# A change to a kernel

A Trainium2 kernel in raw Bass. Each change is traced through the code before it is run; then its result is given, and at the end why.

## The inputs

From the reference program:

~~~python
D_MODEL = 1024
BATCH = 1
SEQ = 2048
DEPTH = 1
N_MIXERS = 4
BLOCK = 128
EPS = 1e-6
SB_HEADS = 16
SB_HEAD_DIM = D_MODEL // SB_HEADS
SB_WIDTH = SB_HEADS * SB_HEAD_DIM
GM_WIDTH = 2 * D_MODEL
GM_CHUNK = 128
GM_GROUPS = 16
CV_WIDTH = 2 * D_MODEL
CV_KERNEL = 31
FX_HEADS = 16
FX_HEAD_DIM = D_MODEL // FX_HEADS
FX_WIDTH = FX_HEADS * FX_HEAD_DIM
kernel_name = "hybrid_sb_gmlp_conv_fox_trunk"
_drawn_inputs = setup_inputs
def setup_inputs(seed: int = 0) -> dict:
    key = jax.random.key(seed)
    ks = iter(jax.random.split(key, 32))
    nA, nB, nC, nD = _layer_counts()
    f32 = jnp.float32
    def nrm(shape, scale):
        return jax.random.normal(next(ks), shape, f32) * scale
    def gain(n, width):
        return 1.0 + nrm((n, width), 0.02)
    d_in = D_MODEL ** -0.5
    return {
        "x": nrm((BATCH, SEQ, D_MODEL), 1.0),
        "a_norm": gain(nA, D_MODEL),
        "a_w_in": nrm((nA, D_MODEL, 4 * SB_WIDTH), d_in),
        "a_w_out": nrm((nA, SB_WIDTH, D_MODEL), SB_WIDTH ** -0.5),
        "b_norm": gain(nB, D_MODEL),
        "b_w_in": nrm((nB, D_MODEL, 3 * GM_WIDTH), d_in),
        "b_v_ln_g": gain(nB, GM_WIDTH),
        "b_v_ln_b": nrm((nB, GM_WIDTH), 0.02),
        "b_w_s": nrm((nB, GM_GROUPS, GM_CHUNK, GM_CHUNK), GM_CHUNK ** -0.5),
        "b_b_s": 1.0 + nrm((nB, GM_GROUPS, GM_CHUNK), 0.1),
        "b_w_out": nrm((nB, GM_WIDTH, D_MODEL), GM_WIDTH ** -0.5),
        "c_norm": gain(nC, D_MODEL),
        "c_w_in": nrm((nC, D_MODEL, 3 * CV_WIDTH), d_in),
        "c_conv_w": nrm((nC, CV_KERNEL, CV_WIDTH), CV_KERNEL ** -0.5),
        "c_conv_b": nrm((nC, CV_WIDTH), 0.02),
        "c_ln_g": gain(nC, CV_WIDTH),
        "c_ln_b": nrm((nC, CV_WIDTH), 0.02),
        "c_w_out": nrm((nC, CV_WIDTH, D_MODEL), CV_WIDTH ** -0.5),
        "d_norm": gain(nD, D_MODEL),
        "d_w_in": nrm((nD, D_MODEL, 4 * FX_WIDTH + FX_HEADS), d_in),
        "d_b_f": 3.0 + nrm((nD, FX_HEADS), 0.5),
        "d_w_out": nrm((nD, FX_WIDTH, D_MODEL), FX_WIDTH ** -0.5),
        "final_norm": 1.0 + nrm((D_MODEL,), 0.02),
    }
def setup_inputs(seed=0):
    import zlib
    import numpy as np
    out = dict(_drawn_inputs(seed))
    spreads = {}
    factors = {'a_norm': 4.658, 'final_norm': 2.825}
    for name, (base, spread) in spreads.items():
        noise = np.random.default_rng([zlib.crc32(name.encode()), seed]).standard_normal(out[name].shape)
        drawn = base * np.exp(spread * noise) if base else spread * noise
        out[name] = __import__('jax').numpy.asarray(drawn.astype(out[name].dtype))
    for name, factor in factors.items():
        out[name] = (out[name] * factor).astype(out[name].dtype)
    return out
~~~

## The kernel

This version passes the check below. Parts that the changes do not touch are left out, as marked.

~~~python
import concourse.bass as bass
from concourse import mybir
from contextlib import ExitStack
F32 = mybir.dt.float32
F32R = mybir.dt.float32r
BF16 = mybir.dt.bfloat16
ALU = mybir.AluOpType
ACT = mybir.ActivationFunctionType
P = 128
S = 2048
D = 1024
H = 16
DH = D // H
KT = D // P
NB = S // P
CH = 512
NC = S // CH
CB = CH // P
EPS = 1e-6
Z_SCALE = DH ** -0.5
HD = D // 2
HH = H // 2
GB = 2
GT = GB * P
SCRATCH = 1024
KB = 1024
AT_IDENT = SCRATCH + 128
AT_HT_HI = AT_IDENT + 512
AT_HT_LO = AT_HT_HI + 64 * KB
BASE = AT_HT_LO + 64 * KB
AT_W = [(BASE + 8 * KB * b, BASE + 8 * KB * b + 4 * KB) for b in range(2)]
# ... lines 32 to 35 left out
AT_DV = BASE + 68 * KB
AT_OST = BASE + 80 * KB
AT_A = BASE + 84 * KB
AT_B = BASE + 86 * KB
AT_MASK = BASE + 88 * KB
AT_VT = BASE + 90 * KB
AT_SMALL = AT_VT + 512
AT_WV = [(BASE, BASE + 16 * KB), (BASE + 32 * KB, BASE + 48 * KB)]
# ... lines 44 to 59 stand in the diff
AT_GT0 = BASE + 32 * KB
AT_M_HI1 = BASE + 40 * KB
AT_M_LO1 = BASE + 48 * KB
AT_XAGAIN = BASE + 56 * KB
AT_NORM_ROW = BASE + 64 * KB
AT_JUNK2 = BASE + 68 * KB
AT_STAT2 = BASE + 70 * KB
def place(nc, name, shape, dt, offset):
    return nc.alloc_sbuf_tensor_at(name, shape, dt, offset=offset)
def as_f32(ap):
    return ap.bitcast(F32)
QPM = 3 * KT
LAST_G = KT - 2
def column_tiles():
    tiles = [("k", 0), ("q", 0), ("k", 1), ("q", 1), ("g", 0)]
    for i in range(2, KT):
        tiles += [("k", i), ("q", i), ("g", i - 1)]
    return tiles + [("g", KT - 1)]
def projection_groups():
    number = {tile: n for n, tile in enumerate(TILES)}
# ... lines 80 to 86 stand in the diff
TILES = column_tiles()
GROUPS = projection_groups()
NT = len(TILES)
NG = len(GROUPS)
GROUP_OF = {(TILES[t][0], TILES[t][1], c): g for g, (t, c) in enumerate(GROUPS)}
FIRST_G = [min(g for g, (t, _) in enumerate(GROUPS) if t == n) for n in range(NT)]
FINAL_G = [max(g for g, (t, _) in enumerate(GROUPS) if t == n) for n in range(NT)]
# ... lines 94 to 99 left out
STEPS = [(h, c, j, r) for h in range(H) for c in range(NC) for j in range(c, NC) for r in range(CB)]
HS = len(STEPS) // H
NS = len(STEPS)
LEAD_SCORES = 9
LEAD_TURN = 2
LEAD_SCAN = 6
# ... lines 106 to 112 stand in the diff
def done_step(g):
    n = -LEAD_SCORES - 1
    while filled(n) < (g + 1) * QPM:
        n += 1
# ... lines 117 to 126 stand in the diff
def sigma_block(m):
    _, c, j, r = STEPS[m]
    return CB - 1 - r if j == c else r
def turn_width(m):
    _, c, j, _ = STEPS[m]
    return (sigma_block(m) + 1) * P if j == c else CH
def chunk_end(m):
    h, c, j, r = STEPS[m]
# ... lines 135 to 150 stand in the diff
        nonlocal count
        ins.then_inc(chain, 1)
        count = count + 1
        dve.wait_ge(chain, count)
    link(nc.vector.reciprocal(recip, root))
    link(nc.vector.tensor_tensor(tmp, recip, recip, ALU.mult))
    link(nc.vector.tensor_tensor(tmp, tmp, mean_sq, ALU.mult))
# ... lines 158 to 164 stand in the diff
            return ctx.enter_context(nc.semaphore(name))
        def sems(name, count):
            return [sem(f"{name}{n}") for n in range(count)]
        ident = place(nc, "ident", [P, P], F32, AT_IDENT)
        hT_hi = place(nc, "hT_hi", [P, NC, KT, CH], F32R, AT_HT_HI)
        hT_lo = place(nc, "hT_lo", [P, NC, KT, CH], F32R, AT_HT_LO)
        wv_hi = [place(nc, f"wv_hi{f}", [P, KT, HD], F32R, AT_WV[f][0]) for f in range(2)]
        wv_lo = [place(nc, f"wv_lo{f}", [P, KT, HD], F32R, AT_WV[f][1]) for f in range(2)]
        wv_raw = [place(nc, f"wv_raw{f}", [P, KT, HD], F32, AT_WV[f][1]) for f in range(2)]
# ... lines 174 to 187 stand in the diff
        w_raw = [place(nc, f"w_raw{b}", [P, KT, P], F32, AT_W[b][1]) for b in range(2)]
        made_hi = place(nc, "made_hi", [P, CH], F32R, AT_A)
        made_lo = place(nc, "made_lo", [P, CH], F32R, AT_B)
        k_parts = place(nc, "k_parts", [P, S], F32R, AT_Y)
        q_parts = [place(nc, f"q_parts{n}", [P, CH], F32R, AT_X + 4 * KB * n) for n in range(2)]
        q_swapped = [place(nc, f"q_swapped{n}", [P, CH], F32R, AT_X + 4 * KB * n + 2 * KB) for n in range(2)]
        dv_head = place(nc, "dv_head", [P, NB, P], F32R, AT_DV)
# ... lines 195 to 200 left out
        og_hi = place(nc, "first_o_hi", [P, KT, GT], F32, AT_OG_HI)
        og_lo = place(nc, "first_o_lo", [P, KT, GT], F32, AT_OG_LO)
        gate = place(nc, "first_gate", [P, KT, GT], F32, AT_GATE)
# ... lines 204 to 206 left out
        t_ps = [pb(f"turn_ps{n}") for n in range(RT)]
        o_ps = pb("o_ps")
        p_ps = [pb(f"proj_ps{n}") for n in range(RP)]
        row_ps = z_ps + t_ps[:2]
        s_ident = sem("ident_ready")
# ... lines 212 to 217 stand in the diff
        s_sumsq = sem("sum_squares_ready")
        s_mean = sem("mean_square_ready")
# ... lines 220 to 226 stand in the diff
        s_v = sem("v_ready")
# ... lines 228 to 239 stand in the diff
        s_wraw = sems("w_raw_loaded", 2)
        s_whi = sem("w_hi_ready")
        s_wlo = sem("w_lo_ready")
        s_p = sem("projected")
        s_phi = sem("made_hi_ready")
# ... lines 245 to 251 stand in the diff
        s_r = sem("scan_ready")
# ... lines 253 to 255 left out
        s_dvused = sem("dv_chunk_used")
        s_o = sem("o_ready")
        s_ost = sem("o_evacuated")
# ... lines 259 to 274 stand in the diff
                def load_x(s):
# ... lines 276 to 278 left out
                def load_xT(s):
                    if s >= 3:
                        sp.wait_ge(s_hlo, s - 2)
# ... lines 282 to 303 stand in the diff
                    sp.dma_start(w_raw[t % 2][:], w_qkg[column_tile_index(TILES[t])]).then_inc(s_wraw[t % 2], 16)
                def load_k(h, j):
                    sp.wait_ge(s_gst, stores_through(GROUP_OF["k", h // 2, j]))
                    if h:
                        sp.wait_ge(s_z, STEPS.index((h - 1, j, j, CB - 1)) + 1)
                    rows, cols = slice(D + h * DH, D + (h + 1) * DH), slice(j * CH, (j + 1) * CH)
                    sp.dma_start(as_f32(k_parts[0:DH, cols]), qk_hi[rows, cols]).then_inc(s_k[j], 16)
                    sp.dma_start(as_f32(k_parts[DH:P, cols]), qk_lo[rows, cols]).then_inc(s_k[j], 16)
                def load_q(h, c):
                    sp.wait_ge(s_gst, stores_through(GROUP_OF["q", h // 2, c]))
                    before = (h, c - 2) if c >= 2 else (h - 1, c + 2)
                    if before[0] >= 0:
                        sp.wait_ge(s_z, STEPS.index((*before, NC - 1, CB - 1)) + 1)
                    rows, cols = slice(h * DH, (h + 1) * DH), slice(c * CH, (c + 1) * CH)
# ... lines 318 to 330 stand in the diff
                load_wv(0, 0)
# ... lines 332 to 341 left out
                for s in range(4, NB):
                    load_xT(s)
                    if s + 1 < NB:
                        load_x(s + 1)
# ... lines 346 to 383 stand in the diff
                        load_q(0, 1)
                    h, at = (n + HS // 2) // HS, (n + HS // 2) % HS - HS // 2
                    if h < H:
                        if h and at == -20:
                            load_k(h, 0)
                        if h and at == -19:
                            load_k(h, 1)
                        if h and at == -17:
# ... lines 392 to 408 stand in the diff
                            load_q(h, 3)
                    if WO_FROM <= n < WO_FROM + KT:
                        k = n - WO_FROM
# ... lines 412 to 464 stand in the diff
                    pe.wait_ge(s_chain, CHAIN * (s + 1))
                    if s >= len(row_ps):
                        pe.wait_ge(s_scaled, s - len(row_ps) + 1)
                    nc.tensor.transpose(row_ps[s % len(row_ps)][:, 0:P], scale[:, s:s + 1].to_broadcast([P, P]),
# ... lines 469 to 499 left out
                def project(start, stop):
                    for i in range(start, stop):
                        g, n = i // QPM, i % QPM
                        t, c = GROUPS[g]
                        if n == 0:
                            if g == FIRST_G[t]:
                                pe.wait_ge(s_wlo, t + 1)
                            if g < RP:
                                pe.wait_ge(s_vst, 2 * NB - RP + g + 1)
                            else:
                                pe.wait_ge(s_plo, g - RP + 1)
                        k, (a, b) = n // 3, ((w_hi, hT_hi), (w_hi, hT_lo), (w_lo, hT_hi))[n % 3]
                        last = nc.tensor.matmul(p_ps[g % RP][:], a[t % 2][:, k, :], b[:, c, k, :],
                                                start=(n == 0), stop=(n == QPM - 1))
                        if n == QPM - 1:
                            last.then_inc(s_p, 1)
# ... lines 516 to 529 left out
                def turn(m):
# ... lines 531 to 534 left out
                    for t in range(turn_width(m) // P):
                        lo = t * P if j == c else 0
                        last = nc.tensor.transpose(t_ps[m % RT][:, t * P:(t + 1) * P],
                                                   u_t[unit][t][:, r * P - lo:(r + 1) * P - lo], ident[:])
                    last.then_inc(s_t, 1)
                def weigh(m):
# ... lines 541 to 547 stand in the diff
                    pe.wait_ge(s_lo, m + 1)
                    weights = dv_head[:, j * CB + sigma_block(m), :]
                    nc.tensor.matmul(o_ps[:, 0:w], weights, rt_hi[m % RT][:, 0:w], start=begin, stop=False)
                    last = nc.tensor.matmul(o_ps[:, 0:w], weights, rt_lo[m % RT][:, 0:w], start=False, stop=end)
                    if end:
# ... lines 553 to 564 stand in the diff
                    if inside(n + LEAD_TURN):
                        if n + LEAD_TURN == RT - 1:
                            pe.wait_ge(s_vT, 1)
# ... lines 568 to 572 left out
            def _(act):
# ... lines 574 to 581 left out
                def h_hi(s):
                    c, tok = block_of(s)
                    act.wait_ge(s_scaled, s + 1)
# ... lines 585 to 591 stand in the diff
                    if v >= 2:
# ... lines 593 to 605 stand in the diff
                    act.wait_ge(s_p, g + 1)
                    if g:
                        act.wait_ge(s_gst, stores_through(g - 1))
                    if kind == "g":
                        nc.scalar.activation(as_f32(made_hi[:]), p_ps[g % RP][:], ACT.Sigmoid).then_inc(s_phi, 1)
# ... lines 611 to 632 left out
                def empty(e):
                    act.wait_ge(s_o, e + 1)
                    if e >= RO:
                        act.wait_ge(s_oout[e % RO], 32 * (e // RO))
                    nc.scalar.activation(o_st[e % RO][:], o_ps[:], ACT.Copy).then_inc(s_ost, 1)
                def store_o(e):
                    h, c = e // NC, e % NC
                    rows, cols = slice(h * DH, (h + 1) * DH), slice(c * CH, (c + 1) * CH)
# ... lines 641 to 650 stand in the diff
                h_hi(1)
# ... lines 652 to 654 left out
                root(2)
# ... lines 656 to 693 stand in the diff
                        empty(ended)
                    if inside(n + LEAD_SCORES):
                        stick(n + LEAD_SCORES)
# ... lines 697 to 702 left out
                    for g in GROUPS_DONE[n]:
# ... lines 704 to 709 stand in the diff
                        nc.scalar.activation(wo_hi[:, k, :], wo_raw[:, k, :], ACT.Copy).then_inc(s_wohi, 1)
            @block.vector
            def _(dve):
                def mean(s):
                    dve.wait_ge(s_sumsq, s + 1)
                    nc.vector.tensor_scalar(stat[:, s, 1:2], stat[:, s, 0:1], 1.0 / D, EPS, ALU.mult, ALU.add).then_inc(s_mean, 1)
                def chain(s):
# ... lines 717 to 723 stand in the diff
                def h_lo(s):
                    c, tok = block_of(s)
                    dve.wait_ge(s_hhi, s + 1)
                    nc.vector.tensor_tensor(hT_lo[:, c, :, tok], xt[s % 3][:], as_f32(hT_hi[:, c, :, tok]),
# ... lines 728 to 742 stand in the diff
                def made_low(g):
                    kind = TILES[GROUPS[g][0]][0]
                    dve.wait_ge(s_phi, g + 1)
                    if kind == "g":
                        nc.vector.tensor_tensor(as_f32(made_lo[:]), p_ps[g % RP][:], as_f32(made_hi[:]), ALU.mult).then_inc(s_plo, 1)
                    else:
                        nc.vector.tensor_tensor(made_lo[:], p_ps[g % RP][:], as_f32(made_hi[:]), ALU.subtract).then_inc(s_plo, 1)
                def scan(m):
# ... lines 751 to 753 left out
                    if j != c:
# ... lines 755 to 757 left out
                        dve.wait_ge(s_r, m - CB + 1)
                    dve.wait_ge(s_u, m + 1)
                    nc.vector.tensor_tensor_scan(u, u, other, start, ALU.mult, op).then_inc(s_r, 1)
                def lo(m):
                    w = turn_width(m)
# ... lines 763 to 768 stand in the diff
# ... lines 769 to 783 left out
                for s in range(2, NB):
# ... lines 785 to 788 left out
                    if s + 3 < NB:
# ... lines 790 to 808 stand in the diff
                    for g in GROUPS_DONE.get(n - 2, []):
                        made_low(g)
                    if inside(n + LEAD_SCAN):
                        scan(n + LEAD_SCAN)
                    if inside(n):
# ... lines 814 to 819 stand in the diff
                        nc.vector.tensor_tensor(wo_lo[:, k, :], wo_raw[:, k, :], as_f32(wo_hi[:, k, :]), ALU.subtract).then_inc(s_wolo, 1)
def output(nc, x, final_norm, o_hi, o_lo, g_dram, out, wo_hi, wo_lo, vT, s_oout, s_gst, first_hi, first_lo, gate1, s_gate1):
    with ExitStack() as ctx:
        def sem(name):
            return ctx.enter_context(nc.semaphore(name))
# ... lines 825 to 831 left out
        xt = place(nc, "x_again", [P, GB, D], F32, AT_XAGAIN)
# ... lines 833 to 835 left out
        yp = [[[ctx.enter_context(nc.psum_tensor(f"y_ps{p}{b}{f}", [P, CH], F32)) for f in range(2)]
               for b in range(GB)] for p in range(2)]
        s_norm = sem("final_norm_loaded")
# ... lines 839 to 841 left out
        s_gated = sem("gated")
# ... lines 843 to 866 left out
        with nc.Block() as block:
# ... lines 868 to 987 left out
            def _(act):
# ... lines 989 to 1021 left out
                for f in range(2):
                    cols = slice(f * CH, (f + 1) * CH)
                    act.wait_ge(s_out, n + 1 + f)
                    act.dma_start(out[n * P:(n + 1) * P, cols], xt[:, b, cols]).then_inc(s_stored[b] if f == 0 else s_last, 16)
# ... lines 1026 to 1036 stand in the diff
        def sem(name):
            return ctx.enter_context(nc.semaphore(name))
        vT = place(nc, "v_first_T", [P, KT, NB], F32, AT_VT)
        wo_hi = place(nc, "wo_hi", [P, KT, D], F32R, AT_WO_HI)
        wo_lo = place(nc, "wo_lo", [P, KT, D], F32R, AT_WO_LO)
        first_hi = place(nc, "gated_hi0", [P, KT, GT], F32R, AT_FIRST_HI)
        first_lo = place(nc, "gated_lo0", [P, KT, GT], F32R, AT_FIRST_LO)
        gate1 = place(nc, "gate1", [P, KT, GT], F32, AT_GATE1)
# ... lines 1045 to 1051 stand in the diff
    import numpy as np
# ... lines 1053 to 1055 left out
    w_v = w_in[:, 2 * D:3 * D].reshape(KT, P, D // CH, CH).transpose(2, 1, 0, 3)
    w_qkg = np.concatenate([w_in[:, :2 * D], w_in[:, 3 * D:]], axis=1).reshape(KT, P, 3 * KT, P).transpose(2, 1, 0, 3)
# ... lines 1058 to 1073 left out
~~~

## The check

Each version is built for the chip and then run in the instruction-level simulator with its race detector on. The run must end, and the outputs must be finite and agree with the reference within bounds. A version can fail by a data race, a semaphore race, a deadlock, NaN or inf, wrong values, a read of memory that it has not written, or a refusal by the build. The simulator fills memory that was never written with NaN and refuses most reads of bytes that still belong to an earlier tile.

## Change 1, to the kernel above

~~~diff
--- before.py
+++ after.py
@@ -44,16 +44,16 @@
 AT_XT = [BASE + 64 * KB, BASE + 68 * KB, BASE + 72 * KB]
 AT_XROW = [BASE + 76 * KB, BASE + 84 * KB]
 AT_VST = AT_OST
-AT_UNIT = [BASE + 16 * KB, BASE + 24 * KB, BASE + 64 * KB, BASE + 72 * KB]
-AT_JUNK = BASE + 91 * KB
+AT_JUNK = BASE + 92 * KB
 AT_VFIRST = AT_U + 16 * KB
+AT_PAIR = BASE + 76 * KB
 AT_WO_HI = AT_HT_HI
 AT_WO_LO = AT_HT_LO
-AT_FIRST_HI = AT_HT_HI + 32 * KB
-AT_FIRST_LO = AT_HT_HI + 40 * KB
-AT_OG_HI = AT_HT_HI + 48 * KB
-AT_OG_LO = AT_HT_HI + 56 * KB
+AT_OG_HI = AT_HT_HI + 32 * KB
+AT_OG_LO = AT_HT_HI + 40 * KB
 AT_GATE = AT_HT_LO + 32 * KB
+AT_FIRST_HI = AT_OG_LO
+AT_FIRST_LO = AT_GATE
 AT_GATE1 = AT_HT_LO + 40 * KB
 AT_OA = BASE
 AT_OB = BASE + 16 * KB
@@ -80,7 +80,8 @@
     order = []
     for i in range(KT):
         k, q = number["k", i], number["q", i]
-        order += [(k, 0), (q, 0), (k, 1), (k, 2), (k, 3), (q, 1), (q, 2), (q, 3)]
+        order += [(k, 0), (q, 0), (k, 1)] if i == 0 else [(k, 0), (k, 1), (q, 0)]
+        order += [(k, 2), (k, 3), (q, 1), (q, 2), (q, 3)]
         if 0 < i < KT - 1:
             order += [(number["g", i - 1], c) for c in range(NC)]
     return order + [(number["g", i], c) for c in range(NC) for i in (LAST_G, KT - 1)]
@@ -106,7 +107,7 @@
 RU, RZ, RT, RO, RP = 3, 2, 3, 2, 2
 BEFORE = 4
 LEAD_FILL = 6
-FILL_NUM, FILL_DEN = 18, 5
+FILL_NUM, FILL_DEN = 171, 50
 def filled(n):
     made = BEFORE * QPM + LEAD_FILL * min(n + 1 + LEAD_SCORES, LEAD_SCORES)
     return min(made + max(n + 1, 0) * FILL_NUM // FILL_DEN, NG * QPM)
@@ -117,10 +118,18 @@
     return n
 DONE = [done_step(g) for g in range(NG)]
 LOAD_W = {DONE[FINAL_G[t - 2]] + 1: t for t in range(2, NT)}
-HI_W = {n + 2: t for n, t in LOAD_W.items()}
-LO_W = {n + 4: t for n, t in LOAD_W.items()}
+HI_W = {n + 5: t for n, t in LOAD_W.items()}
+LO_W = {n + 7: t for n, t in LOAD_W.items()}
 GROUPS_DONE = {n: [g for g in range(BEFORE, NG) if DONE[g] == n] for n in range(-LEAD_SCORES, NS + 8)}
 WO_FROM = DONE[GROUP_OF["g", KT - 1, 1]] + 1
+def each_head(offsets):
+    return {max(HS * h + at, -LEAD_SCORES): (h, j) for h in range(H) for j, at in enumerate(offsets) if h or j > 1}
+PAIR_LOAD = each_head((-17, -14, -10, -3))
+PAIR_DIF = each_head((-14, -11, -7, 0))
+PAIR_HI = each_head((-12, -9, -5, 2))
+PAIR_LO = each_head((-10, -7, -3, 4))
+FIRST_FROM = max(DONE[GROUP_OF["g", KT - 1, 2]] + 1, NS - HS + 4 * CB + 3)
+FIRST_PARTS = 4
 def score_cols(m):
     _, c, j, r = STEPS[m]
     return r * P if j == c else 0
@@ -135,16 +144,6 @@
     return NC * h + c if j == NC - 1 and r == CB - 1 else None
 def inside(m):
     return 0 <= m < NS
-def unit_steps():
-    steps = []
-    for s in range(NB, 2 * NB + 3):
-        units = [(0, s - NB)] if s < 2 * NB else []
-        steps.append(units + ([(1, s - NB - 3)] if s >= NB + 3 else []))
-    return steps
-UNIT_STEPS = unit_steps()
-UNITS = [u for units in UNIT_STEPS for u in units]
-RV = 4
-UNIT_NUMBER = {u: e for e, u in enumerate(UNITS)}
 CHAIN = 5
 def rms_chain(nc, dve, chain, count, mean_sq, root, recip, tmp):
     def link(ins):
@@ -158,7 +157,7 @@
     link(nc.vector.tensor_scalar(tmp, tmp, -0.5, 1.5, ALU.mult, ALU.add))
     link(nc.vector.tensor_tensor(recip, recip, tmp, ALU.mult))
     return count
-def values_and_attention(nc, x, xT, a_norm, w_v, w_qkg, w_out, v_dram, qk_hi, qk_lo, g_dram, dv_dram, o_hi, o_lo,
+def values_and_attention(nc, x, xT, a_norm, w_v, w_qkg, w_out, v_dram, qk_hi, qk_lo, g_dram, o_hi, o_lo,
                          wo_hi, wo_lo, vT, s_oout, s_gst, first_hi, first_lo, gate1, s_gate1):
     with ExitStack() as ctx:
         def sem(name):
@@ -174,14 +173,13 @@
         xt = [place(nc, f"x_T{n}", [P, KT, P], F32, at) for n, at in enumerate(AT_XT)]
         xrow = [place(nc, f"x_rows{n}", [P, D], F32, at) for n, at in enumerate(AT_XROW)]
         vst = [place(nc, f"v_stage{n}", [P, HD], F32, AT_VST + 2 * KB * n) for n in range(2)]
-        va = [place(nc, f"v_here{n}", [P, HD], F32, at) for n, at in enumerate(AT_UNIT)]
-        vb = [place(nc, f"v_next{n}", [P, HD], F32, at + 2 * KB) for n, at in enumerate(AT_UNIT)]
-        dvp = [place(nc, f"dv_parts{n}", [P, HH, 2, DH], F32R, at + 4 * KB) for n, at in enumerate(AT_UNIT)]
+        va = [place(nc, f"v_here{n}", [P, CB, DH], F32, AT_PAIR + 2 * KB * n) for n in range(2)]
+        vb = [place(nc, f"v_next{n}", [P, CB, DH], F32, AT_PAIR + 2 * KB * n + KB) for n in range(2)]
         junk = place(nc, "square_junk", [P, D], BF16, AT_JUNK)
         norm_col = place(nc, "a_norm_col", [P, KT], F32, AT_SMALL)
         stat = place(nc, "stat", [P, NB, 4], F32, AT_SMALL + 32)
         scale = place(nc, "token_scale", [P, NB], F32, AT_SMALL + 32 + 256)
-        zeros = place(nc, "zeros", [DH // 2, D // (DH // 2)], F32, AT_SMALL + 352)
+        zeros = place(nc, "zeros", [H, DH], F32, AT_SMALL + 352)
         v_first = place(nc, "v_first_rows", [NB, D], F32, AT_VFIRST)
         w_hi = [place(nc, f"w_hi{b}", [P, KT, P], F32R, AT_W[b][0]) for b in range(2)]
         w_lo = [place(nc, f"w_lo{b}", [P, KT, P], F32R, AT_W[b][1]) for b in range(2)]
@@ -212,6 +210,7 @@
         s_norm = sem("norm_col_loaded")
         s_x = sems("x_loaded", 2)
         s_xT = sems("xT_loaded", 3)
+        s_wnormed = sem("w_raw_times_norm")
         s_wvraw = [sems(f"wv{f}_raw_loaded", 4) for f in range(2)]
         s_wvhi = sem("wv_hi_ready")
         s_wvlo = sem("wv_lo_ready")
@@ -220,7 +219,6 @@
         s_root = sem("root_ready")
         s_chain = sem("rms_chain")
         s_row = sem("scale_turned")
-        s_normed = sem("xT_times_norm")
         s_scaled = sem("xT_scaled")
         s_hhi = sem("hT_hi_ready")
         s_hlo = sem("hT_lo_ready")
@@ -228,12 +226,11 @@
         s_vst = sem("v_evacuated")
         s_vout = sems("v_stored", 2)
         s_zero = sem("zero_row_ready")
-        s_zout = sem("zero_row_stored")
-        s_va = sems("v_pair_loaded", RV)
+        s_vrow = sem("v_first_rows_stored")
+        s_va = sems("v_pair_loaded", 2)
         s_dif = sem("dv_ready")
         s_dhi = sem("dv_hi_ready")
         s_dlo = sem("dv_lo_ready")
-        s_dvout = sems("dv_stored", RV)
         s_vfirst = sem("v_first_loaded")
         s_vturned = sem("v_first_turned")
         s_vT = sem("v_first_ready")
@@ -245,7 +242,6 @@
         s_plo = sem("made_lo_ready")
         s_k = sems("k_chunk_loaded", NC)
         s_q = sems("q_chunk_loaded", 2)
-        s_dv = sems("dv_chunk_loaded", NC)
         s_const = sem("constants_ready")
         s_z = sem("scores_ready")
         s_u = sem("u_ready")
@@ -259,16 +255,24 @@
         s_woraw = sems("w_out_raw_loaded", KT)
         s_wohi = sem("w_out_hi_ready")
         s_wolo = sem("w_out_lo_ready")
-        s_group = sems("first_group_part_loaded", 2)
-        s_gated = sem("first_group_steps")
+        s_group = sem("first_group_loaded")
+        s_gsum = sem("first_group_summed")
+        s_gstart = sem("first_group_started")
+        s_gated = sem("first_group_gated")
+        s_ghi = sem("first_group_hi_ready")
         def block_of(s):
             return s // CB, slice((s % CB) * P, (s % CB + 1) * P)
+        def first_ks(part):
+            return range(part * KT // FIRST_PARTS, (part + 1) * KT // FIRST_PARTS)
         def quarter(q):
             return slice(2 * q, 2 * q + 2)
         def v_stored(eng, v):
             eng.wait_ge(s_vout[v % 2], 16 * (v // 2 + 1))
-        def unit_stored(eng, e):
-            eng.wait_ge(s_dvout[e % RV], 16 * (e // RV + 1))
+        def dv_free(eng, h, j):
+            if h and j < NC - 1:
+                eng.wait_ge(s_dvused, (NC - 1) * (h - 1) + j + 1)
+            if h and j == NC - 1:
+                eng.wait_ge(s_o, NC * h)
         with nc.Block() as block:
             @block.sync
             def _(sp):
@@ -282,22 +286,13 @@
                     sp.dma_start(xt[s % 3][:], xT[s]).then_inc(s_xT[s % 3], 16)
                 def load_wv(f, q):
                     sp.dma_start(wv_raw[f][:, quarter(q), :], w_v[f, :, quarter(q), :]).then_inc(s_wvraw[f][q], 16)
-                def load_unit(e):
-                    f, t = UNITS[e]
-                    v = NB * f + t
-                    cols = slice(f * HD, (f + 1) * HD)
-                    v_stored(sp, v)
-                    if t < NB - 1:
-                        v_stored(sp, v + 1)
-                    if e >= RV:
-                        unit_stored(sp, e - RV)
-                    sp.dma_start(va[e % RV][:], v_dram[t * P:(t + 1) * P, cols]).then_inc(s_va[e % RV], 16)
-                    sp.dma_start(vb[e % RV][:], v_dram[t * P + 1:(t + 1) * P + 1, cols]).then_inc(s_va[e % RV], 16)
-                def store_unit(e):
-                    f, t = UNITS[e]
-                    sp.wait_ge(s_dlo, e + 1)
-                    sp.dma_start(dv_dram[f * HH:(f + 1) * HH, :, t, :].rearrange("h p n -> p h n"),
-                                 as_f32(dvp[e % RV][:]).rearrange("p h a n -> p h (a n)")).then_inc(s_dvout[e % RV], 16)
+                def load_pair(h, j):
+                    d = NC * h + j
+                    if d >= 2:
+                        sp.wait_ge(s_dlo, d - 1)
+                    blocks = slice(j * CB, (j + 1) * CB)
+                    sp.dma_start(va[d % 2][:], v_dram[h, 0:P, blocks, :]).then_inc(s_va[d % 2], 16)
+                    sp.dma_start(vb[d % 2][:], v_dram[h, 1:P + 1, blocks, :]).then_inc(s_va[d % 2], 16)
                 def load_w(t):
                     if t >= 2:
                         sp.wait_ge(s_p, FINAL_G[t - 2] + 1)
@@ -318,13 +313,6 @@
                     for tile, top, bottom in ((q_parts, qk_hi, qk_lo), (q_swapped, qk_lo, qk_hi)):
                         sp.dma_start(as_f32(tile[c % 2][0:DH, :]), top[rows, cols]).then_inc(s_q[c % 2], 16)
                         sp.dma_start(as_f32(tile[c % 2][DH:P, :]), bottom[rows, cols]).then_inc(s_q[c % 2], 16)
-                def load_dv(h, j):
-                    if h and j < NC - 1:
-                        sp.wait_ge(s_dvused, (NC - 1) * (h - 1) + j + 1)
-                    if h and j == NC - 1:
-                        sp.wait_ge(s_o, NC * h)
-                    sp.dma_start(as_f32(dv_head[:, j * CB:(j + 1) * CB, :]),
-                                 dv_dram[h][:, j * CB:(j + 1) * CB, :]).then_inc(s_dv[j], 16)
                 load_x(0)
                 load_xT(0)
                 sp.dma_start(norm_col[:], a_norm).then_inc(s_norm, 16)
@@ -346,38 +334,27 @@
                     if s in (7, 9, 11, 13):
                         load_wv(1, (s - 7) // 2)
                 sp.wait_ge(s_zero, 1)
-                sp.dma_start(v_dram[S, :].rearrange("(a n) -> a n", a=DH // 2), zeros[:]).then_inc(s_zout, 16)
-                sp.wait_ge(s_hlo, NB)
+                sp.dma_start(v_dram[:, P, NB - 1, :], zeros[:]).then_inc(s_vrow, 16)
                 sp.wait_ge(s_v, NB)
                 load_w(0)
                 load_w(1)
-                sp.wait_ge(s_zout, 16)
-                e_load = e_store = 0
-                for units in UNIT_STEPS:
-                    ready = e_load
-                    for _ in units:
-                        load_unit(e_load)
-                        e_load += 1
-                    while e_store < ready:
-                        store_unit(e_store)
-                        e_store += 1
                 sp.wait_ge(s_v, 2 * NB)
-                sp.dma_start(v_first[:], v_dram[0:S, :].rearrange("(b p) n -> b p n", p=P)[:, 0, :]).then_inc(s_vfirst, 16)
-                while e_store < len(UNITS):
-                    store_unit(e_store)
-                    e_store += 1
-                for e in range(len(UNITS) - RV, len(UNITS)):
-                    unit_stored(sp, e)
+                for v in range(2 * NB - 2, 2 * NB):
+                    v_stored(sp, v)
+                sp.wait_ge(s_vrow, 16 * (2 * (NB - 1) + 1))
+                sp.dma_start(v_first[:].rearrange("t (h n) -> t h n", h=H),
+                             v_dram[:, 0, :, :].rearrange("h t n -> t h n")).then_inc(s_vfirst, 16)
+                load_pair(0, 0)
+                load_pair(0, 1)
                 load_k(0, 0)
                 load_q(0, 0)
                 load_k(0, 1)
-                load_dv(0, 0)
                 load_k(0, 2)
-                for j in range(1, NC):
-                    load_dv(0, j)
                 for n in range(-LEAD_SCORES, NS):
                     if n in LOAD_W:
                         load_w(LOAD_W[n])
+                    if n in PAIR_LOAD:
+                        load_pair(*PAIR_LOAD[n])
                     if n == DONE[GROUP_OF["k", 0, 3]] + 3:
                         load_k(0, 3)
                     if n == DONE[GROUP_OF["q", 0, 1]] + 3:
@@ -392,17 +369,9 @@
                             load_k(h, 2)
                         if h and at == -14:
                             load_q(h, 0)
-                        if h and at == -12:
-                            load_dv(h, 0)
-                        if h and at == -11:
-                            load_dv(h, 1)
                         if h and at == -9:
                             load_k(h, 3)
                             load_q(h, 1)
-                        if h and at == -7:
-                            load_dv(h, 2)
-                        if h and at == 1:
-                            load_dv(h, 3)
                         if at == 12:
                             load_q(h, 2)
                         if at == 19:
@@ -412,53 +381,30 @@
                         if k == 0:
                             sp.wait_ge(s_p, GROUP_OF["g", KT - 1, 1] + 1)
                         sp.dma_start(wo_raw[:, k, :], w_out[k * P:(k + 1) * P, :]).then_inc(s_woraw[k], 16)
-                    first_part = NS - HS + 3
-                    if n == first_part:
-                        sp.wait_ge(s_p, NG)
+                    if n == FIRST_FROM:
+                        sp.wait_ge(s_p, GROUP_OF["g", KT - 1, 2] + 1)
                         sp.wait_ge(s_gst, stores_through(GROUP_OF["g", KT - 1, 0]))
+                        sp.wait_ge(s_oout[0], 32 * ((H - 1) * NC // 2 + 1))
+                        sp.wait_ge(s_oout[1], 32 * (H - 1) * NC // 2)
+                        for tile, src in ((og_hi, o_hi), (og_lo, o_lo), (gate, g_dram)):
+                            sp.dma_start(tile[:], src[:, 0:GT].rearrange("(k p) t -> p k t", p=P)).then_inc(s_group, 16)
                         sp.dma_start(gate1[:], g_dram.rearrange("(k p) t -> p k t", p=P)[:, :, GT:2 * GT]).then_inc(s_gate1, 16)
-                        for par in range(2):
-                            sp.wait_ge(s_oout[par], 32 * (H - 2) * NC // 2)
-                    if n == NS - HS + 4 * CB + 3:
-                        sp.wait_ge(s_oout[0], 32 * ((H - 1) * NC // 2 + 1))
-                    if n in (first_part, NS - HS + 4 * CB + 3):
-                        part = int(n > first_part)
-                        k = slice(KT - 1, KT) if part else slice(0, KT - 1)
-                        rows = slice(k.start * P, k.stop * P)
-                        for tile, src in ((gate, g_dram), (og_hi, o_hi), (og_lo, o_lo)):
-                            sp.dma_start(tile[:, k, :], src[rows, 0:GT].rearrange("(k p) t -> p k t", p=P)).then_inc(s_group[part], 16)
             @block.gpsimd
             def _(pool):
                 nc.gpsimd.memset(ident[:], 0.0).then_inc(s_ident, 1)
                 pool.wait_ge(s_ident, 1)
                 nc.gpsimd.affine_select(out=ident[:], in_=ident[:], compare_op=ALU.not_equal, fill=1.0, base=0,
                                         pattern=[[-1, P]], channel_multiplier=1).then_inc(s_ident, 1)
-                pool.wait_ge(s_norm, 16)
-                for s in range(NB):
-                    pool.wait_ge(s_xT[s % 3], 16 * (s // 3 + 1))
-                    for k in range(KT):
-                        last = nc.gpsimd.tensor_scalar(xt[s % 3][:, k, :], xt[s % 3][:, k, :], norm_col[:, k:k + 1], None, ALU.mult)
-                    last.then_inc(s_normed, 1)
                 nc.gpsimd.memset(unbroken[:], 1.0).then_inc(s_const, 1)
                 pool.wait_ge(s_const, 1)
                 nc.gpsimd.affine_select(out=unbroken[:], in_=unbroken[:], compare_op=ALU.is_ge, fill=0.0, base=0,
                                         pattern=[[-1, CH]], channel_multiplier=1).then_inc(s_const, 1)
-                done = 0
-                def link(ins):
-                    nonlocal done
-                    done += 1
-                    ins.then_inc(s_gated, 1)
-                    pool.wait_ge(s_gated, done)
-                pool.wait_ge(s_vT, 1)
-                for part, k in enumerate((slice(0, KT - 1), slice(KT - 1, KT))):
-                    pool.wait_ge(s_group[part], 48)
-                    link(nc.gpsimd.tensor_tensor(og_hi[:, k, :], og_hi[:, k, :], og_lo[:, k, :], ALU.add))
-                    blocks = og_hi[:, k, :].rearrange("p k (b t) -> p k b t", t=P)
-                    start_v = vT[:, k, 0:GB].unsqueeze(3).to_broadcast([P, k.stop - k.start, GB, P])
-                    link(nc.gpsimd.tensor_tensor(blocks, blocks, start_v, ALU.add))
-                    link(nc.gpsimd.tensor_tensor(og_hi[:, k, :], og_hi[:, k, :], gate[:, k, :], ALU.mult))
-                    link(nc.gpsimd.tensor_copy(first_hi[:, k, :], og_hi[:, k, :]))
-                    link(nc.gpsimd.tensor_tensor(first_lo[:, k, :], og_hi[:, k, :], as_f32(first_hi[:, k, :]), ALU.subtract))
+                pool.wait_ge(s_norm, 16)
+                for t in range(NT):
+                    pool.wait_ge(s_wraw[t % 2], 16 * (t // 2 + 1))
+                    for k in range(KT):
+                        last = nc.gpsimd.tensor_scalar(w_raw[t % 2][:, k, :], w_raw[t % 2][:, k, :], norm_col[:, k:k + 1], None, ALU.mult)
+                    last.then_inc(s_wnormed, 1)
             @block.tensor
             def _(pe):
                 def turn_scale(s):
@@ -541,7 +487,7 @@
                     h, c, j, r = STEPS[m]
                     w = turn_width(m)
                     if c == 0 and r == 0:
-                        pe.wait_ge(s_dv[j], 16 * (h + 1))
+                        pe.wait_ge(s_dlo, NC * h + j + 1)
                     begin, end = j == c and r == 0, j == NC - 1 and r == CB - 1
                     if begin and NC * h + c:
                         pe.wait_ge(s_ost, NC * h + c)
@@ -553,12 +499,11 @@
                         last.then_inc(s_o, 1)
                     elif j == c and r == CB - 1:
                         last.then_inc(s_dvused, 1)
-                project(0, 2 * QPM)
+                project(0, filled(-LEAD_SCORES - 1))
                 pe.wait_ge(s_vfirst, 16)
                 for k in range(KT):
                     last = nc.tensor.transpose(t_ps[2][:, k * NB:(k + 1) * NB], v_first[:, k * P:(k + 1) * P], ident[0:NB, 0:NB])
                 last.then_inc(s_vturned, 1)
-                project(2 * QPM, filled(-LEAD_SCORES - 1))
                 for n in range(-LEAD_SCORES, NS):
                     if inside(n + LEAD_SCORES):
                         scores(n + LEAD_SCORES)
@@ -585,7 +530,9 @@
                     nc.scalar.activation(hT_hi[:, c, :, tok], xt[s % 3][:], ACT.Copy).then_inc(s_hhi, 1)
                 def wv_high(f, q):
                     act.wait_ge(s_wvraw[f][q], 16)
-                    nc.scalar.activation(wv_hi[f][:, quarter(q), :], wv_raw[f][:, quarter(q), :], ACT.Copy).then_inc(s_wvhi, 1)
+                    for k in range(2 * q, 2 * q + 2):
+                        last = nc.scalar.activation(wv_hi[f][:, k, :], wv_raw[f][:, k, :], ACT.Copy, scale=norm_col[:, k:k + 1])
+                    last.then_inc(s_wvhi, 1)
                 def empty_v(v):
                     f, t = v // NB, v % NB
                     act.wait_ge(s_v, v + 1)
@@ -593,13 +540,18 @@
                         v_stored(act, v - 2)
                     nc.scalar.activation(vst[v % 2][:], p_ps[v % 2][:], ACT.Copy).then_inc(s_vst, 1)
                     act.wait_ge(s_vst, v + 1)
-                    act.dma_start(v_dram[t * P:(t + 1) * P, f * HD:(f + 1) * HD], vst[v % 2][:]).then_inc(s_vout[v % 2], 16)
-                def dv_hi(e):
-                    act.wait_ge(s_dif, e + 1)
-                    nc.scalar.activation(dvp[e % RV][:, :, 0, :], va[e % RV][:].rearrange("p (h n) -> p h n", h=HH),
-                                         ACT.Copy).then_inc(s_dhi, 1)
+                    heads = slice(f * HH, (f + 1) * HH)
+                    rows = vst[v % 2][:].rearrange("p (h n) -> p h n", h=HH)
+                    act.dma_start(v_dram[heads, 0:P, t, :].rearrange("h p n -> p h n"), rows).then_inc(s_vout[v % 2], 16)
+                    if t:
+                        act.dma_start(v_dram[heads, P:P + 1, t - 1, :].rearrange("h p n -> p h n"), rows[0:1]).then_inc(s_vrow, 16)
+                def dv_hi(h, j):
+                    d = NC * h + j
+                    act.wait_ge(s_dif, d + 1)
+                    dv_free(act, h, j)
+                    nc.scalar.activation(dv_head[:, j * CB:(j + 1) * CB, 0:DH], va[d % 2][:], ACT.Copy).then_inc(s_dhi, 1)
                 def weight_hi(t):
-                    act.wait_ge(s_wraw[t % 2], 16 * (t // 2 + 1))
+                    act.wait_ge(s_wnormed, t + 1)
                     nc.scalar.activation(w_hi[t % 2][:], w_raw[t % 2][:], ACT.Copy).then_inc(s_whi, 1)
                 def made_high(g):
                     kind = TILES[GROUPS[g][0]][0]
@@ -641,10 +593,22 @@
                     act.wait_ge(s_ost, e + 1)
                     act.dma_start(o_hi[rows, cols], o_st[e % RO][0:DH, :]).then_inc(s_oout[e % RO], 16)
                     act.dma_start(o_lo[rows, cols], o_st[e % RO][DH:P, :]).then_inc(s_oout[e % RO], 16)
+                def first_start(part):
+                    act.wait_ge(s_gsum, part + 1)
+                    for k in first_ks(part):
+                        for b in range(GB):
+                            tok = slice(b * P, (b + 1) * P)
+                            last = nc.scalar.activation(og_hi[:, k, tok], og_hi[:, k, tok], ACT.Identity, bias=vT[:, k, b:b + 1])
+                    last.then_inc(s_gstart, 1)
+                def first_high(part):
+                    act.wait_ge(s_gated, part + 1)
+                    k = slice(first_ks(part).start, first_ks(part).stop)
+                    nc.scalar.activation(first_hi[:, k, :], og_hi[:, k, :], ACT.Copy).then_inc(s_ghi, 1)
                 square(0)
                 root(0)
                 square(1)
                 root(1)
+                act.wait_ge(s_norm, 16)
                 wv_high(0, 0)
                 h_hi(0)
                 wv_high(0, 1)
@@ -656,38 +620,32 @@
                 square(3)
                 root(3)
                 square(4)
-                e = 0
-                for s in range(2, 2 * NB + 3):
+                for s in range(2, 2 * NB + 2):
                     if s + 2 < NB:
                         root(s + 2)
                     if s < NB:
                         h_hi(s)
                     if s + 3 < NB:
                         square(s + 3)
-                    if s - 2 < 2 * NB:
-                        empty_v(s - 2)
+                    empty_v(s - 2)
                     if s in (9, 11, 13, 15):
                         wv_high(1, (s - 9) // 2)
-                    if s in (NB + 1, NB + 2):
-                        weight_hi(s - NB - 1)
-                    if NB <= s < 2 * NB + 2:
-                        for _ in UNIT_STEPS[s - NB]:
-                            dv_hi(e)
-                            e += 1
+                    if s in (NB + 3, NB + 5):
+                        weight_hi((s - NB - 3) // 2)
                 made_high(0)
                 store_made(0)
-                dv_hi(e)
                 made_high(1)
                 store_made(1)
-                act.wait_ge(s_vturned, 1)
-                nc.scalar.activation(vT[:].rearrange("p k b -> p (k b)"), t_ps[2][:, 0:KT * NB], ACT.Copy).then_inc(s_vT, 1)
+                dv_hi(0, 0)
+                dv_hi(0, 1)
                 for g in range(2, BEFORE):
                     made_high(g)
                     store_made(g)
-                for e in range(len(UNITS) - RV, len(UNITS)):
-                    unit_stored(act, e)
+                act.wait_ge(s_vturned, 1)
+                nc.scalar.activation(vT[:].rearrange("p k b -> p (k b)"), t_ps[2][:, 0:KT * NB], ACT.Copy).then_inc(s_vT, 1)
                 for v in range(2 * NB - 2, 2 * NB):
                     v_stored(act, v)
+                act.wait_ge(s_vrow, 16 * (2 * (NB - 1) + 1))
                 for n in range(-LEAD_SCORES, NS + 2):
                     ended = chunk_end(n - 1) if inside(n - 1) else None
                     if ended is not None:
@@ -704,6 +662,14 @@
                         made_high(g)
                     if n in HI_W:
                         weight_hi(HI_W[n])
+                    if n in PAIR_HI:
+                        dv_hi(*PAIR_HI[n])
+                    part = (n - FIRST_FROM - 5) // 2
+                    if 0 <= part < FIRST_PARTS and (n - FIRST_FROM) % 2:
+                        first_start(part)
+                    part = (n - FIRST_FROM - 8) // 2
+                    if 0 <= part < FIRST_PARTS and (n - FIRST_FROM) % 2 == 0:
+                        first_high(part)
                     k = (n - WO_FROM - 3) // 3
                     if (n - WO_FROM) % 3 == 0 and 0 <= k < KT:
                         act.wait_ge(s_woraw[k], 16)
@@ -717,7 +683,7 @@
                     dve.wait_ge(s_root, s + 1)
                     rms_chain(nc, dve, s_chain, CHAIN * s, stat[:, s, 1:2], stat[:, s, 2:3], scale[:, s:s + 1], stat[:, s, 3:4])
                 def scaled(s):
-                    dve.wait_ge(s_normed, s + 1)
+                    dve.wait_ge(s_xT[s % 3], 16 * (s // 3 + 1))
                     dve.wait_ge(s_row, s + 1)
                     row = row_ps[s % len(row_ps)][:, 0:P].unsqueeze(1).to_broadcast([P, KT, P])
                     nc.vector.tensor_tensor(xt[s % 3][:], xt[s % 3][:], row, ALU.mult).then_inc(s_scaled, 1)
@@ -728,15 +694,20 @@
                                             ALU.subtract).then_inc(s_hlo, 1)
                 def wv_low(f, q):
                     dve.wait_ge(s_wvhi, 4 * f + q + 1)
-                    nc.vector.tensor_tensor(wv_lo[f][:, quarter(q), :], wv_raw[f][:, quarter(q), :],
-                                            as_f32(wv_hi[f][:, quarter(q), :]), ALU.subtract).then_inc(s_wvlo, 1)
-                def dif(e):
-                    dve.wait_ge(s_va[e % RV], 32 * (e // RV + 1))
-                    nc.vector.tensor_tensor(va[e % RV][:], vb[e % RV][:], va[e % RV][:], ALU.subtract).then_inc(s_dif, 1)
-                def dv_low(e):
-                    dve.wait_ge(s_dhi, e + 1)
-                    nc.vector.tensor_tensor(dvp[e % RV][:, :, 1, :], va[e % RV][:].rearrange("p (h n) -> p h n", h=HH),
-                                            as_f32(dvp[e % RV][:, :, 0, :]), ALU.subtract).then_inc(s_dlo, 1)
+                    for k in range(2 * q, 2 * q + 2):
+                        last = nc.vector.scalar_tensor_tensor(wv_lo[f][:, k, :], wv_raw[f][:, k, :], norm_col[:, k:k + 1],
+                                                              as_f32(wv_hi[f][:, k, :]), ALU.mult, ALU.subtract)
+                    last.then_inc(s_wvlo, 1)
+                def dif(h, j):
+                    d = NC * h + j
+                    dve.wait_ge(s_va[d % 2], 32 * (d // 2 + 1))
+                    nc.vector.tensor_tensor(va[d % 2][:], vb[d % 2][:], va[d % 2][:], ALU.subtract).then_inc(s_dif, 1)
+                def dv_low(h, j):
+                    d = NC * h + j
+                    dve.wait_ge(s_dhi, d + 1)
+                    blocks = slice(j * CB, (j + 1) * CB)
+                    nc.vector.tensor_tensor(dv_head[:, blocks, DH:P], va[d % 2][:], as_f32(dv_head[:, blocks, 0:DH]),
+                                            ALU.subtract).then_inc(s_dlo, 1)
                 def weight_lo(t):
                     dve.wait_ge(s_whi, t + 1)
                     nc.vector.tensor_tensor(w_lo[t % 2][:], w_raw[t % 2][:], as_f32(w_hi[t % 2][:]), ALU.subtract).then_inc(s_wlo, 1)
@@ -763,6 +734,18 @@
                     dve.wait_ge(s_hi, m + 1)
                     nc.vector.tensor_tensor(rt_lo[m % RT][:, 0:w], t_ps[m % RT][:, 0:w],
                                             as_f32(rt_hi[m % RT][:, 0:w]), ALU.subtract).then_inc(s_lo, 1)
+                def first_sum(part):
+                    dve.wait_ge(s_group, 48)
+                    k = slice(first_ks(part).start, first_ks(part).stop)
+                    nc.vector.tensor_tensor(og_hi[:, k, :], og_hi[:, k, :], og_lo[:, k, :], ALU.add).then_inc(s_gsum, 1)
+                def first_gate(part):
+                    dve.wait_ge(s_gstart, part + 1)
+                    k = slice(first_ks(part).start, first_ks(part).stop)
+                    nc.vector.tensor_tensor(og_hi[:, k, :], og_hi[:, k, :], gate[:, k, :], ALU.mult).then_inc(s_gated, 1)
+                def first_low(part):
+                    dve.wait_ge(s_ghi, part + 1)
+                    k = slice(first_ks(part).start, first_ks(part).stop)
+                    nc.vector.tensor_tensor(first_lo[:, k, :], og_hi[:, k, :], as_f32(first_hi[:, k, :]), ALU.subtract)
                 nc.vector.memset(zeros[:], 0.0).then_inc(s_zero, 1)
                 mean(0)
                 chain(0)
@@ -790,19 +773,15 @@
                         mean(s + 3)
                     if s in (9, 11, 13, 15):
                         wv_low(1, (s - 9) // 2)
-                e = 0
-                for s, units in enumerate(UNIT_STEPS[:-1]):
-                    for n in range(len(units)):
-                        dif(e + n)
-                    for n in range(len(units)):
-                        dv_low(e + n)
-                    e += len(units)
-                    if s in (1, 2):
-                        weight_lo(s - 1)
+                weight_lo(0)
+                weight_lo(1)
                 made_low(0)
-                dif(e)
-                dv_low(e)
-                for g in range(1, BEFORE):
+                made_low(1)
+                dif(0, 0)
+                dif(0, 1)
+                dv_low(0, 0)
+                dv_low(0, 1)
+                for g in range(2, BEFORE):
                     made_low(g)
                 dve.wait_ge(s_const, 2)
                 for n in range(-LEAD_SCORES, NS + 2):
@@ -814,6 +793,19 @@
                         lo(n)
                     if n in LO_W:
                         weight_lo(LO_W[n])
+                    if n in PAIR_DIF:
+                        dif(*PAIR_DIF[n])
+                    if n in PAIR_LO:
+                        dv_low(*PAIR_LO[n])
+                    part = (n - FIRST_FROM - 5) // 2
+                    if 0 <= part < FIRST_PARTS and (n - FIRST_FROM) % 2:
+                        first_sum(part)
+                    part = (n - FIRST_FROM - 7) // 2
+                    if 0 <= part < FIRST_PARTS and (n - FIRST_FROM) % 2:
+                        first_gate(part)
+                    part = (n - FIRST_FROM - 9) // 2
+                    if 0 <= part < FIRST_PARTS and (n - FIRST_FROM) % 2:
+                        first_low(part)
                     k = (n - WO_FROM - 6) // 3
                     if (n - WO_FROM) % 3 == 0 and 0 <= k < KT:
                         dve.wait_ge(s_wohi, k + 1)
@@ -1026,11 +1018,10 @@
 def stick_breaking_layer(nc, x, xT, a_norm, w_v, w_qkg, w_out, final_norm, out):
     def scratch(name, shape, dt):
         return nc.dram_tensor(name, shape, dt, kind="Internal").ap()
-    v_dram = scratch("v_rows", [S + 1, D], F32)
+    v_dram = scratch("v_rows", [H, P + 1, NB, DH], F32)
     qk_hi = scratch("qk_hi_cols", [2 * D, S], F32)
     qk_lo = scratch("qk_lo_cols", [2 * D, S], F32)
     g_dram = scratch("gate_cols", [D, S], F32)
-    dv_dram = scratch("dv_parts_dram", [H, P, NB, P], F32)
     o_hi = scratch("o_hi_cols", [D, S], F32)
     o_lo = scratch("o_lo_cols", [D, S], F32)
     with ExitStack() as ctx:
@@ -1045,7 +1036,7 @@
         s_oout = [sem(f"o_stored{n}") for n in range(RO)]
         s_gst = sem("made_stored")
         s_gate1 = sem("gate1_loaded")
-        values_and_attention(nc, x, xT, a_norm, w_v, w_qkg, w_out, v_dram, qk_hi, qk_lo, g_dram, dv_dram, o_hi, o_lo,
+        values_and_attention(nc, x, xT, a_norm, w_v, w_qkg, w_out, v_dram, qk_hi, qk_lo, g_dram, o_hi, o_lo,
                              wo_hi, wo_lo, vT, s_oout, s_gst, first_hi, first_lo, gate1, s_gate1)
         output(nc, x, final_norm, o_hi, o_lo, g_dram, out, wo_hi, wo_lo, vT, s_oout, s_gst, first_hi, first_lo, gate1, s_gate1)
 def kernel(**inputs):
~~~

### Trace

1. Hunks in order.
- Addresses: `AT_UNIT` goes. `AT_JUNK` moves to BASE+92 KB, `AT_PAIR` is new at BASE+76 KB, and `og_hi`/`og_lo`/`gate` sit in hT chunk 2. `first_hi` takes over `og_lo`'s bytes and `first_lo` takes over `gate`'s.
- Schedule: group order k0,k1,q0 for i>0, fill rate 171/50, `HI_W`/`LO_W` later, `PAIR_*` maps, `FIRST_FROM`. `UNIT_STEPS` goes.
- Tiles: small `va`/`vb` pairs replace units, and `zeros` becomes [16,64].
- Semaphores: `s_wnormed`, `s_vrow`, `s_gsum`, `s_gstart`, `s_ghi` are added. `s_normed`, `s_zout`, `s_dvout`, `s_dv` go.
- SP: `load_pair` replaces unit and dv loads, the first group loads at once, and the `s_hlo` wait goes.
- Pool: scales `w_raw` instead of `xt`, and the gating leaves Pool.
- PE: waits on `s_dlo`, and the projection prologue is merged.
- ACT/DVE: norm folded into `w_v`, a second v store on `s_vrow`, dv built in `dv_head`, the first group in four parts.
- DRAM: `v_dram` becomes [H, P+1, NB, DH].

2. Space. `zeros` runs from AT_SMALL+352 for 256 bytes. AT_SMALL is BASE+92672, so it ends at BASE+93280, past 91 KB (93184). `junk` therefore had to move, and at 92 KB (94208) it clears it. BASE = 1024+128+512+131072 = 132736, and `junk` ends at 132736+94208+2048 = 228992, under 229376 (224 KiB). `va`/`vb` fill 76..80 KB, between `dv_head` (68..76) and `o_st` (80..84). The addresses in lines 32 to 35 are left out, so whether something else sits there cannot be read. `xrow[0]` also covers 76..80 KB. Its last `square` feeds mean, chain, scaled, h_hi, h_lo and v, and `load_pair(0, 0)` follows `sp.wait_ge(s_v, 2 * NB)`, so it is dead by then.

3. Norm folding. ACT waits `s_norm` before `wv_high`. `wv_hi` = rounded raw*norm, and `wv_low` computes raw*norm minus hi in place over `wv_raw`, after `s_wvhi`. DVE reads `norm_col` behind that semaphore, hence behind the load. Pool waits `s_wraw[t % 2]` at 16*(t//2+1), and `weight_hi` waits `s_wnormed` t+1. For t=0 that is 16 then 1; for t=23, 192 then 24. `load_w(t)` waits `s_p` for the tile two before, so Pool's in-place write has been consumed. Pool has SBUF operands only. Each value is scaled exactly once, and `scaled` now multiplies only by the row.

4. Removed `sp.wait_ge(s_hlo, NB)`: does `load_w` overwrite something live? `w_*` sit at BASE..16 KB, which is `wv_hi0`, and `sp.wait_ge(s_v, NB)` covers all sixteen f=0 reads. It needs no more.

5. `v_dram` contents. Block t, partition p goes to [h, p, t, :]. For t>0, row 0 also goes to [h, 128, t-1, :]. Slot [h,128,15,:] gets the zeros. `vb` reads rows 1..128, so it is the next token, with zero at the end. `s_vrow` receives 15 stores per half, 30 in all, plus one from SP: 31*16. Both waits ask for `16 * (2 * (NB - 1) + 1)` = 496, the full total, so no partial completion can satisfy them. Final-store waits on `s_vout` cover the main stores before `load_pair`.

6. Now the staging tile of those two stores. `empty_v(v)` writes `vst[v % 2]`, then issues store A (`...then_inc(s_vout[v % 2], 16)`) and, where t is nonzero, store B from `rows[0:1]` (`...then_inc(s_vrow, 16)`). B reads partition 0 of `vst[v % 2]`. Who waits for B before the tile is written again?
- v=0: t=0, A only.
- v=1: A1, then B1, both reading `vst[1]`.
- v=2: waits `v_stored(act, 0)`, that is `s_vout[0]` ≥ 16; writes `vst[0]`; issues A2, B2.
- v=3: waits `s_v` ≥ 4 and `v_stored(act, 1)`, that is `s_vout[1]` ≥ 16. Only A1 raises it so far. ACT then writes `vst[1]`, including partition 0.
B1's completion appears only in `s_vrow`, and ACT's first wait on `s_vrow` comes after all 32 evacuations.

7. Could A1's completion imply B1's? B1 was issued after A1, so it would have to run the other way. The Trainium skill's page on DMA bandwidth and descriptors says that completion is not FIFO per issuing engine and that the completion semaphore is the ordering available. No later DMA's completion has been waited on by v=3 either: A2 is first awaited in `empty_v(4)`. PE and DVE touch neither store. So B1's read of `vst[1]` and ACT's write for v=3 are unordered. The same holds at a middle trip: v=18 (t=2) leaves B18 reading `vst[0]`, and `empty_v(20)` waits only `s_vout[0]` ≥ 160. The last such pair is B29 against `empty_v(31)`. If the DMA loses, row 0 of the wrong block lands in `v_dram`; the missing order exists on every schedule.

8. Remaining: dv pairs. `load_pair` d≥2 waits `s_dlo` ≥ d-1, so the slot is finished. `dv_free` for (1,0) asks `s_dvused` ≥ 1, incremented at the c=0 diagonal, the last use of chunk 0. For (1,3) it asks `s_o` ≥ 4, the end of head 0. PE waits `s_dlo` ≥ 4h+j+1. (0,2) loads at -9 with low part at -3, used at step 8; (0,3) has its low part at 4, used at step 12. (1,0) has hi at 28, after step 3. No cycle appears.

9. First group. NG=96, and index 93 is g7 chunk 2. It needs 94*24 = 2256 matmuls; 150 + 616*171//50 = 2256, so it is done at n=615 and `FIRST_FROM` = max(616, 619) = 619. The load waits for that group, so hT chunk 2 (32..48 KB) is free. Output 60 is the 31st even one, and `32 * 31` matches. Sums run at n=624..630, starts the same, gates at 626..632, highs at 627..633, lows at 628..634, all below 642.
Overlays: `first_hi` part writes come after `s_gated`, behind the `og_lo` read in `first_sum`. `first_lo` comes after `s_ghi`, behind the gate read. `first_low` raises nothing; its reader is in the next block.
Group 95 finishes at n=629, with its DVE half at 631. The last `wo_lo` is at 629.

10. Weighing. The sums, the counts and the scheduling close. The fault met first is in the v phase, from v=1 against v=3: the extra row-0 store reads `vst` with only `s_vrow` to show its end, while reuse of the tile waits on `s_vout` alone. The race detector is expected to report this DMA read against the ACT write before any numeric comparison; wrong values would be the consequence only if the detector treated the two as ordered.

Verdict before the run: it fails with a data race (chance of passing: 7 in 100).

### Result

The version failed with a data race.

~~~text
RaceCondition: Single-core race (core 0)
WRITE(v_stage1_70) without proper synchronization with prior op READ(v_stage1_70) that updates v_first_rows_stored to 16, but this WRITE only waited on v_first_rows_stored >= 0. The prior op is SDMA packets on HWDGE queue of Activation (qActDynamicHW) engines 0,1,2,3,4,5,6,7 (#2 on engine 0).
Prior Instruction I-11585 : ACT DMACopy out=[dt.float32@v_rows_set+131072:[[132096, 8], [1, 1], [1, 64]]] in=[dt.float32@v_stage1_70_set:[[512, 1], [64, 8], [1, 64]]] queue=qActDynamicHW mode=Copy oob_is_err=True cce_op=AluOpType.bypass single_packet=False ant_dge_precooked=False  update:S[v_first_rows_stored]+=16
Current Instruction I-11608 : ACT Activation wait:S[v_stored1]>=16 out=[dt.float32@v_stage1_70_set:[[512, 128], [1, 512]]] in=[dt.float32@proj_ps1_set:[[512, 128], [1, 512]], 0, 1, 0] func=ActivationFunctionType.Copy  update:S[v_evacuated]++1
~~~

## Trying a fix

Steps 6 and 7 found this. The READ of `v_stage1_70` is the row store of v=1, raising `v_first_rows_stored` (`s_vrow`) to 16; the WRITE is the v=3 Activation, waiting only on `v_stored1` >= 16. Putting both stores on `s_vout` gives exact per-slot totals; counting shared `s_vrow` would not.

~~~diff
--- before.py
+++ after.py
@@ -268,5 +268,5 @@
             return slice(2 * q, 2 * q + 2)
         def v_stored(eng, v):
-            eng.wait_ge(s_vout[v % 2], 16 * (v // 2 + 1))
+            eng.wait_ge(s_vout[v % 2], 16 * (2 * (v // 2 + 1) - (1 - v % 2) * (v // NB + 1)))
         def dv_free(eng, h, j):
             if h and j < NC - 1:
@@ -342,5 +342,5 @@
                 for v in range(2 * NB - 2, 2 * NB):
                     v_stored(sp, v)
-                sp.wait_ge(s_vrow, 16 * (2 * (NB - 1) + 1))
+                sp.wait_ge(s_vrow, 16)
                 sp.dma_start(v_first[:].rearrange("t (h n) -> t h n", h=H),
                              v_dram[:, 0, :, :].rearrange("h t n -> t h n")).then_inc(s_vfirst, 16)
@@ -545,5 +545,5 @@
                     act.dma_start(v_dram[heads, 0:P, t, :].rearrange("h p n -> p h n"), rows).then_inc(s_vout[v % 2], 16)
                     if t:
-                        act.dma_start(v_dram[heads, P:P + 1, t - 1, :].rearrange("h p n -> p h n"), rows[0:1]).then_inc(s_vrow, 16)
+                        act.dma_start(v_dram[heads, P:P + 1, t - 1, :].rearrange("h p n -> p h n"), rows[0:1]).then_inc(s_vout[v % 2], 16)
                 def dv_hi(h, j):
                     d = NC * h + j
@@ -646,5 +646,5 @@
                 for v in range(2 * NB - 2, 2 * NB):
                     v_stored(act, v)
-                act.wait_ge(s_vrow, 16 * (2 * (NB - 1) + 1))
+                act.wait_ge(s_vrow, 16)
                 for n in range(-LEAD_SCORES, NS + 2):
                     ended = chunk_end(n - 1) if inside(n - 1) else None
~~~

Every odd v makes two stores; every even v makes two except v=0 and v=16. The waits for v=1, 2, 16, 30 and 31 thus ask for 32, 48, 256, 480 and 512, each the whole total issued on that slot. `s_vrow` keeps only the zero store, 16. No space changes. A wrong total would deadlock or race, but these close; the main remaining risk is a later fault in the pair or first-group phases that this stop hid. Chance of passing: 84 in 100.

The patched version deadlocked.

~~~text
DeadlockException: Deadlock detected!
simulate(): machine quiescent with 23 timeline(s) still parked — deadlock:
  core 0 I-10459: parked on SemWait { wait: SyncWait { sync_type: semaphore, id: 166, ant_name: Some("o_evacuated"), wait_mode: sem_ge_imm, wait_value: Some(56), wait_reg: None }, receive_overhead_ns: 12 }
  core 0 I-1296: parked on SemWait { wait: SyncWait { sync_type: semaphore, id: 144, ant_name: Some("w_raw_loaded0"), wait_mode: sem_ge_imm, wait_value: Some(192), wait_reg: None }, receive_overhead_ns: 35 }
  core 0 I-1297: parked on DeviceAcquire { device: Engine { engine: Pool, component: WAIT_STAGE }, role: OTHER, parts: DeviceParts { mask: 65535, mode: 0 } }
  core 0 I-1298: parked on DeviceAcquire { device: Engine { engine: Pool, component: WAIT_STAGE }, role: OTHER, parts: DeviceParts { mask: 65535, mode: 0 } }
[cut]
~~~

### A second try, on top of the first

The race is gone; a fault it hid now shows, and the message is cut. Pool's `w_raw_loaded0` >= 192 is tile 22; PE's `o_evacuated` >= 56 opens chunk 56 at step 560. Group 85, `("q", 7, 1)`, needs 86*24 = 2064 matmuls. At 171/50 it ends at n=559; at 18/5 it ended at 531. SP reaches `load_q(14, 1)` at 560-9 = 551 and waits for that store. Behind it stands `load_w(22)`, due at 553, which `weight_hi(22)` needs at ACT's n=558, before ACT can make group 85 at 559: a cycle. The slower rate set it off. SP must issue tile 22 first; offset 3 does that, keeping the new rate and order. `load_k(14, 2)` and `load_k(14, 3)` also wait, but their groups end at 545 and 552, before any tile-22 need.

~~~diff
--- before.py
+++ after.py
@@ -372,4 +372,5 @@
                         if h and at == -9:
                             load_k(h, 3)
+                        if h and at == 3:
                             load_q(h, 1)
                         if at == 12:
~~~

SP now issues `load_w(22)` at 553 and `load_q(14, 1)` at 563, after group 85's low half at DVE's n=561. PE wants that chunk for step 576, at n=567, so no cycle should remain there. `q_parts` order and counts are unchanged. Tile 23 is tight: its low half is at DVE's n=581 and PE asks at 580, which holds only if the left-out high half of the weights runs a step ahead, as the parked PE suggests. Chance of passing: 77 in 100.

The patched version passed the check.

The run confirms both patches together, in the simulator and not on a chip. They cure both faults. Given up is lead: for heads 1 to 15 the chunk-1 query load is issued 4 steps before PE asks for it, not 16, though only head 14 was shown to need the move. The second forecast guessed at left-out lines over tile 23's timing; the pass does not prove that reading. The first patch was run alone and deadlocked; the second was not run without the first. The printed part of the deadlock message shows Pool waiting for tile 22 and PE waiting for chunk 55's evacuation; the waits of SP and ACT in the ring were worked out from the code.

## Why change 1 failed

A staging tile may be rewritten only when every DMA that reads it has finished reading it. Before the change each tile had one store, so a count of one store per use was exact. The second store is issued after the first, so the first store's semaphore cannot stand for the second. A chip could therefore store the wrong block's row; how often is not run.

The second fault has its own rule. SP issues its loads in program order, so a load that waits for a result holds back all loads after it. If another engine needs one of those before it can make the result, the engines wait in a ring. Before the change the fill rate of 18/5 made query group 85 twenty steps before its load, and that load never held the weights back. At 171/50 the group came eight steps after it.

The trace in hindsight. The first forecast named the right race, and steps 6 and 7 decided it. Step 8 looked for a cycle among the dv pairs only. Step 10 was false where it said that the scheduling closes: no step set the moved group completions against the unchanged offsets of `load_k` and `load_q`. The first run with the race cured showed that this count was owed. The first try's forecast expected a hidden fault in the pair or first-group phases; it lay in the query load. Step 2 left lines 32 to 35 open; the patched version passes the check with them as they were, though they cannot be read here.

To carry over. When a change adds a second DMA that reads a staging tile, check that the wait guarding the tile's reuse also covers that DMA's read, by its own completion or by another order that holds, because the first store's semaphore says nothing about the second. When it also slows a producer's schedule, recount each fixed-step load that waits on that producer, and what is queued behind it.
